# A change to a kernel

A Trainium2 kernel in Tile for eight cores. Each change is traced through the code before it is run; then its result is given, and at the end why.

## The inputs

From the reference program:

~~~python
D_MODEL = 2048
BATCH = 1
SEQ = 512
DEPTH = 1
CONV_WIDTH = D_MODEL // 2
CONV_KERNEL = 31
SSM_WIDTH = D_MODEL // 2
SSM_GROUP = 16
SSM_GROUPS = SSM_WIDTH // SSM_GROUP
SSM_STATE = 64
N_BRANCHES = 2
IN_WIDTH = 2 * CONV_WIDTH + SSM_WIDTH + N_BRANCHES * D_MODEL
PEER_HEADS = 8
PEER_KEYS = 128
PEER_EXPERTS = PEER_KEYS * PEER_KEYS
PEER_QDIM = 256
PEER_HALF = PEER_QDIM // 2
PEER_TOPK = 16
PEER_TOKEN_BLOCK = 128
RMS_EPS = 1e-6
LN_EPS = 1e-5
DT_MIN = 1e-3
DT_MAX = 1e-1
kernel_name = "hybrid_conv_s5_peer_block"
~~~

The reference program's inputs, by name, type and shape, before any split over the cores:

~~~text
x: bfloat16 [1, 512, 2048]
norm_mix: bfloat16 [1, 2048]
w_in: bfloat16 [1, 2048, 7168]
b_gate: bfloat16 [1, 4096]
conv_w_dw: bfloat16 [1, 31, 1024]
conv_b_dw: bfloat16 [1, 1024]
conv_ln_g: bfloat16 [1, 1024]
conv_ln_b: bfloat16 [1, 1024]
conv_w_out: bfloat16 [1, 1024, 2048]
ssm_a_re: bfloat16 [1, 64, 64]
ssm_a_im: bfloat16 [1, 64, 64]
ssm_log_dt: bfloat16 [1, 64]
ssm_b_re: bfloat16 [1, 64, 64, 16]
ssm_b_im: bfloat16 [1, 64, 64, 16]
ssm_c_re: bfloat16 [1, 64, 16, 64]
ssm_c_im: bfloat16 [1, 64, 16, 64]
ssm_d: bfloat16 [1, 1024]
ssm_w_val: bfloat16 [1, 1024, 2048]
ssm_w_gate: bfloat16 [1, 1024, 2048]
w_out: bfloat16 [1, 2048, 2048]
norm_ffn: bfloat16 [1, 2048]
peer_w_q: bfloat16 [1, 2048, 2048]
peer_sub_keys: bfloat16 [1, 8, 2, 128, 128]
peer_u: bfloat16 [1, 16384, 2048]
peer_v: bfloat16 [1, 16384, 2048]
norm_final: bfloat16 [2048]
~~~

## The kernel

This version passes the check below. Parts that the changes do not touch are left out, as marked.

~~~python
import math
import concourse.bass as bass
import concourse.tile as tile
from concourse import mybir
F32 = mybir.dt.float32
BF = mybir.dt.bfloat16
I32 = mybir.dt.int32
ALU = mybir.AluOpType
ACTF = mybir.ActivationFunctionType
AX = mybir.AxisListType
ALL = ("core_a", "core_b", "hbm")
GROUPS = [list(range(8))]
def input_shard_spec():
    c2 = (None, None, ALL)
    c1 = (None, ALL)
    return {
        "conv_w_dw": c2,
        "conv_b_dw": c1,
        "conv_ln_g": c1,
        "conv_ln_b": c1,
        "conv_w_out": c2,
        "ssm_a_re": (None, ALL, None),
# ... lines 23 to 38 left out
def kernel(tc, ins, outs):
    nc = tc.nc
    out = outs[0]
    pid = nc.partition_id()
    from contextlib import ExitStack
    st = ExitStack()
    with st:
        big = st.enter_context(tc.tile_pool(name="big", bufs=1))
        cst = st.enter_context(tc.tile_pool(name="cst", bufs=1))
        wk = st.enter_context(tc.tile_pool(name="wk", bufs=1))
        ps = st.enter_context(tc.tile_pool(name="ps", bufs=1, space=bass.MemoryType.PSUM))
        def B(name, shape, dt, off):
            return big.tile(shape, dt, name=name, offset=off)
        def acc(dt=F32, shape=None):
            return ps.tile(shape or [128, 512], dt, name="acc", tag="acc", bufs=4)
        def sd(dt=F32, shape=None):
            return ps.tile(shape or [128, 512], dt, name="sd", tag="sd", bufs=2)
        def tpb(shape, dt=BF):
            return ps.tile(shape, dt, name="tpb", tag="tpb", bufs=2)
        def work(dt=F32, shape=None):
            return wk.tile(shape or [128, 512], dt, name="work", tag="work", bufs=6)
        def ag(o, i, pattern="R p f -> S p R f", rearr=False):
            with tc.collective(replica_groups=GROUPS, shared_outs=[o], sems=1) as cc:
                (recv,) = cc.sems
                kw = {"rearrange": pattern} if rearr else {"repeat": pattern}
                inc = cc.remote_dma_broadcast_einops(o, i, remote_sem=recv, **kw)
                cc.wait_inc(recv, inc, acquire=[o])
        ET = mybir.EngineType
        st.enter_context(tc.manual_schedule(engines={ET.PE, ET.DVE, ET.Activation}))
        V, S, T, G = nc.vector, nc.scalar, nc.tensor, nc.gpsimd
        identb = cst.tile([128, 128], BF, name="identb")
        identf = cst.tile([128, 128], F32, name="identf")
        onesf = cst.tile([128, 128], F32, name="onesf")
        G.memset(identf[:], 1.0)
        G.affine_select(out=identf[:], in_=identf[:], pattern=[[-1, 128]], compare_op=ALU.is_equal,
                        fill=0.0, base=0, channel_multiplier=1)
        V.tensor_copy(identb[:], identf[:])
        V.memset(onesf[:], 1.0)
        x_sb = B("x_sb", [128, 4, 2048], BF, 110592)
        xv = ins["x"][0].rearrange("(t p) d -> p t d", p=128)
        w_in = B("w_in", [128, 16, 896], BF, 36864)
        wv = ins["w_in"][0].rearrange("(k p) n -> p k n", p=128)
        def load_x(dc):
            nc.sync.dma_start(out=x_sb[:, :, dc * 512:(dc + 1) * 512], in_=xv[:, :, dc * 512:(dc + 1) * 512])
        def load_w(o, n, b0, hh):
            nc.sync.dma_start(out=w_in[:, hh * 8:hh * 8 + 8, o:o + n],
                              in_=wv[:, hh * 8:hh * 8 + 8, bass.ds(pid * n + b0, n)])
        a_raw = cst.tile([8, 2, 64], BF, name="a_raw")
        ldt = cst.tile([8, 1], BF, name="ldt")
        nc.gpsimd.dma_start(out=ldt[:], in_=ins["ssm_log_dt"][0].unsqueeze(1))
        for i, nm in enumerate(("ssm_a_re", "ssm_a_im")):
            nc.gpsimd.dma_start(out=a_raw[:, i], in_=ins[nm][0])
        braw = cst.tile([128, 2, 4, 16], BF, name="braw")
        for i, nm in enumerate(("ssm_b_re", "ssm_b_im")):
            nc.gpsimd.dma_start(out=braw[:, i], in_=ins[nm][0].rearrange("(P g) n h -> (g n) P h", g=2))
        vr1 = cst.tile([16, 128], BF, name="vr1")
        nc.scalar.dma_start(out=vr1[:], in_=ins["norm_mix"][0].rearrange("(k p) -> k p", p=128))
        load_x(0)
        load_x(1)
        load_w(0, 128, 0, 0)
        load_x(2)
        load_w(0, 128, 0, 1)
        load_x(3)
        for hh in range(2):
            load_w(128, 128, 1024, hh)
        vr = cst.tile([33, 128], BF, name="vr")
        nc.scalar.dma_start(out=vr[0:31, :], in_=ins["conv_w_dw"][0])
        nc.scalar.dma_start(out=vr[31:32, :], in_=ins["conv_b_dw"][:, :])
        nc.scalar.dma_start(out=vr[32:33, :], in_=ins["conv_ln_g"][:, :])
        vr2 = cst.tile([8, 128], BF, name="vr2")
        nc.sync.dma_start(out=vr2[0:1, :], in_=ins["conv_ln_b"][:, :])
        nc.sync.dma_start(out=vr2[1:2, :], in_=ins["ssm_d"][:, :])
        nc.sync.dma_start(out=vr2[2:4, :], in_=ins["norm_ffn"][0].rearrange("(k p) -> k p", p=128))
        craw = cst.tile([128, 2, 64], BF, name="craw")
        for i, nm in enumerate(("ssm_c_re", "ssm_c_im")):
            nc.sync.dma_start(out=craw[:, i], in_=ins[nm][0].rearrange("g h n -> (g h) n"))
        for hh in range(2):
            load_w(256, 128, 2048, hh)
        for o, b0 in ((384, 3072), (640, 5120)):
            for hh in range(2):
                load_w(o, 256, b0, hh)
        wb3 = B("wb3", [128, 3, 8, 256], BF, 81920)
        for i, nm in enumerate(("conv_w_out", "ssm_w_val", "ssm_w_gate")):
            nc.sync.dma_start(out=wb3[:, i], in_=ins[nm][0].rearrange("(k p) n -> p k n", p=128))
        xo = B("xo", [128, 4, 256], BF, 157696)
        nc.sync.dma_start(out=xo[:], in_=xv[:, :, bass.ds(pid * 256, 256)])
        w_out = B("w_out", [128, 16, 256], BF, 94208)
        nc.sync.dma_start(out=w_out[:], in_=ins["w_out"][0].rearrange("(k p) n -> p k n", p=128))
        w_q = B("w_q", [128, 16, 256], BF, 102400)
        nc.sync.dma_start(out=w_q[:], in_=ins["peer_w_q"][0].rearrange("(k p) n -> p k n", p=128))
        kraw = cst.tile([128, 2, 128], BF, name="kraw")
        nc.sync.dma_start(out=kraw[:], in_=ins["peer_sub_keys"][0, 0].rearrange("c n d -> n c d"))
        iok = cst.tile([128, 64], F32, name="iok")
        G.iota(iok[:], pattern=[[1, 64]], base=0, channel_multiplier=0, allow_small_or_imprecise_dtypes=True)
        glu = cst.tile([128, 544], BF, name="glu")
        G.memset(glu[:, 0:30], 0.0)
        npow = 9
        XB = B("XB", [128, 2, 8, 4, 32], BF, 0)
        XC = B("XC", [128, 2, npow, 4, 32], BF, 4096)
        G.memset(XB[:].rearrange("p a b c d -> p (a b c d)").bitcast(F32), 0.0)
        G.memset(XC[:].rearrange("p a b c d -> p (a b c d)").bitcast(F32), 0.0)
        pm = cst.tile([128, 4], F32, name="pm")
        G.memset(pm[:], 0.0)
        for P in range(4):
            G.memset(pm[32 * P:32 * P + 32, P:P + 1], 1.0)
        bgv = ins["b_gate"][0].rearrange("(b k p) -> b k p", b=2, p=128)
        for i in range(2):
            nc.gpsimd.dma_start(out=vr2[4 + 2 * i:6 + 2 * i, :], in_=bgv[i, bass.ds(pid * 2, 2), :])
        def run(*chains):
            for i in range(max(len(c) for c in chains)):
                for c in chains:
                    if i < len(c):
                        c[i]()
        def rsqrt_steps(dst, src, n):
            hx = wk.tile([128, n], F32, name="hx", tag="hx", bufs=2)
            ti = wk.tile([128, n], I32, name="ti", tag="ti", bufs=2)
            yv = wk.tile([128, n], F32, name="yv", tag="yv", bufs=2)
# ... lines 156 to 167 left out
            ]
        def rsqrt(dst, src, n):
            run(rsqrt_steps(dst, src, n))
        pend = []
        def rep_fin():
            r, p = pend.pop(0)
            V.tensor_copy(r[:], p[:])
        def rep_dg(v4):
            dg = work()
            for tt in range(4):
                V.tensor_scalar(dg[:, tt * 128:(tt + 1) * 128], identf[:], v4[:, tt:tt + 1], None, op0=ALU.mult)
            return dg
        def rep_mm(dg, dst=None):
            p = sd()
            T.matmul(p[:], onesf[:], dg[:], start=True, stop=True)
            r = dst if dst is not None else work()
            pend.append((r, p))
            return r
        def rep_rows(v4, dst=None, fin=True):
            r = rep_mm(rep_dg(v4), dst)
            if fin:
                rep_fin()
            return r
        vec = cst.tile([128, 64], F32, name="vec")
        tpv = tpb([128, 16])
        T.transpose(tpv[:], vr1[:], identb[0:16, 0:16])
        V.tensor_copy(vec[:, 0:16], tpv[:])
        xgT = B("xgT", [128, 16, 512], BF, 20480)
        ss = cst.tile([128, 4, 4], F32, name="ss")
        rs = cst.tile([128, 4], F32, name="rs")
        rrep = cst.tile([128, 512], F32, name="rrep")
        diag = B("diag", [128, 31, 128], BF, 143360)
        pa = acc()
        def x_T(dc):
            for k in range(dc * 4, dc * 4 + 4):
                tp = tpb([128, 512])
                for tt in range(4):
                    T.transpose(tp[:, tt * 128:(tt + 1) * 128], x_sb[:, tt, k * 128:(k + 1) * 128], identb[:])
                V.tensor_scalar(xgT[:, k, :], tp[:], vec[:, k:k + 1], None, op0=ALU.mult)
        def x_sq(dc):
            for tt in range(4):
                junk = wk.tile([128, 512], BF, name="junk", tag="junk", bufs=1)
                S.activation(junk[:], x_sb[:, tt, dc * 512:(dc + 1) * 512], ACTF.Square, accum_out=ss[:, tt, dc:dc + 1])
        def mm_in(p, o, k0, k1):
            for k in range(k0, k1):
                T.matmul(p[:], w_in[:, k, o:o + 128], xgT[:, k, :], start=(k == 0), stop=(k == 15))
        def mk_diag(E, k0, k1):
            n = k1 - k0
            E.tensor_tensor(diag[:, k0:k1, :], identb[:].unsqueeze(1).broadcast_to([128, n, 128]),
                            vec[:, 16 + k0:16 + k1].unsqueeze(2).broadcast_to([128, n, 128]), op=ALU.mult)
        MAGIC = 12582912.0
        TWO_PI = 6.2831850
        x_T(0)
        x_sq(0)
        x_T(1)
        x_sq(1)
        dt8 = cst.tile([8, 1], F32, name="dt8")
        S.activation(dt8[:], ldt[:], ACTF.Exp)
        mm_in(pa, 0, 0, 8)
        ldA = cst.tile([8, 4, 2, 64], F32, name="ldA")
        a2 = a_raw[:].unsqueeze(2).broadcast_to([8, 2, 2, 64])
        V.tensor_copy(ldA[:, 0:2], a2)
        V.tensor_scalar(ldA[:, 2:4], a2, dt8[:], None, op0=ALU.mult)
        x_T(2)
        x_sq(2)
        tpv2 = tpb([128, 33])
        T.transpose(tpv2[:], vr[:], identb[0:33, 0:33])
        V.tensor_copy(vec[:, 16:49], tpv2[:])
        pa_t = sd(F32, [128, 4, 8])
        for i in range(4):
            T.transpose(pa_t[:, i, :], ldA[:, i].rearrange("g d n -> g (d n)"), identf[0:8, 0:8])
        la = cst.tile([128, 4, 4], F32, name="la")
        for g2 in range(2):
            V.tensor_copy(la[g2 * 64:(g2 + 1) * 64],
                          pa_t[g2 * 64:(g2 + 1) * 64].rearrange("p i (P g) -> p i P g", g=2)[:, :, :, g2])
        lam = la[:, 0:2]
        mm_in(pa, 0, 8, 12)
        mk = cst.tile([128, 4, npow], F32, name="mk")
        ang = B("ang", [128, 588], F32, 15872)
        rnd = B("rnd", [128, 588], F32, 73728)
        turn = cst.tile([128, 4], F32, name="turn")
        turn8 = cst.tile([128, 4], F32, name="turn8")
        t8r = cst.tile([128, 4], F32, name="t8r")
        V.tensor_tensor(mk[:], la[:, 2].unsqueeze(2).broadcast_to([128, 4, npow]),
                        iok[:, 0:npow].unsqueeze(1).broadcast_to([128, 4, npow]), op=ALU.mult)
        V.tensor_scalar(turn[:], la[:, 3], 1.0 / (2 * math.pi), None, op0=ALU.mult)
        V.tensor_scalar(turn8[:], la[:, 3], 8.0 / (2 * math.pi), None, op0=ALU.mult)
        V.tensor_tensor(ang[:, 0:36].rearrange("p (a b) -> p a b", a=4), turn[:].unsqueeze(2).broadcast_to([128, 4, npow]),
                        iok[:, 0:npow].unsqueeze(1).broadcast_to([128, 4, npow]), op=ALU.mult)
        V.tensor_scalar(t8r[:], turn8[:], MAGIC, MAGIC, op0=ALU.add, op1=ALU.subtract)
        V.tensor_scalar(ang[:, 72:76], turn[:], 0.5, None, op0=ALU.mult)
        V.tensor_tensor(turn8[:], turn8[:], t8r[:], op=ALU.subtract)
        V.tensor_scalar(ang[:, 36:72], ang[:, 0:36], 0.25, None, op0=ALU.add)
        V.tensor_tensor(ang[:, 76:332].rearrange("p (a b) -> p a b", a=4), turn8[:].unsqueeze(2).broadcast_to([128, 4, 64]),
                        iok[:].unsqueeze(1).broadcast_to([128, 4, 64]), op=ALU.mult)
        mk_diag(G, 16, 24)
        mk_diag(G, 24, 31)
        S.activation(mk[:], mk[:], ACTF.Exp)
        x_T(3)
        x_sq(3)
        mm_in(pa, 0, 12, 16)
        pg = acc()
        mm_in(pg, 128, 0, 16)
        V.tensor_scalar(ang[:, 332:588], ang[:, 76:332], 0.25, None, op0=ALU.add)
        V.tensor_scalar(rnd[:], ang[:], MAGIC, MAGIC, op0=ALU.add, op1=ALU.subtract)
        V.tensor_tensor(ang[:], ang[:], rnd[:], op=ALU.subtract)
        S.activation(ang[:], ang[:], ACTF.Sin, scale=TWO_PI)
        V.tensor_reduce(rs[:], ss[:], axis=AX.X, op=ALU.add)
        sk = ang[:, 0:36].rearrange("p (a b) -> p a b", a=4)
        ck = ang[:, 36:72].rearrange("p (a b) -> p a b", a=4)
        sh = ang[:, 72:76]
        sinb = ang[:, 76:332].rearrange("p (a b) -> p a b", a=4)
        cosb = ang[:, 332:588].rearrange("p (a b) -> p a b", a=4)
        hs = cst.tile([128, 8, 4], F32, name="hs")
        V.tensor_scalar(rs[:], rs[:], 1.0 / 2048, 1e-6, op0=ALU.mult, op1=ALU.add)
        tt_ = V.tensor_tensor
        M_, A_, S_ = ALU.mult, ALU.add, ALU.subtract
# ... lines 285 to 293 left out
        wkr = cst.tile([128, 4, 8], F32, name="wkr")
        wki = cst.tile([128, 4, 8], F32, name="wki")
        t8 = cst.tile([128, 4, 8], F32, name="t8")
        t8b = cst.tile([128, 4, 8], F32, name="t8b")
# ... lines 298 to 318 left out
        rep_fin()
        ga = work()
        gg = work()
        V.tensor_tensor(gg[:], pg[:], rrep[:], op=ALU.mult)
        S.activation(gg[:], gg[:], ACTF.Sigmoid)
        V.tensor_tensor(ga[:], pa[:], rrep[:], op=ALU.mult)
        run([
            lambda: tt_(wkr[:], ck[:, :, 0:8], frb, op=M_),
            lambda: tt_(t8[:], sk[:, :, 0:8], fib, op=M_),
            lambda: tt_(wkr[:], wkr[:], t8[:], op=S_),
        ], [
            lambda: tt_(wki[:], ck[:, :, 0:8], fib, op=M_),
            lambda: tt_(t8b[:], sk[:, :, 0:8], frb, op=M_),
            lambda: tt_(wki[:], wki[:], t8b[:], op=A_),
        ])
        mk_diag(V, 0, 8)
        mk_diag(V, 8, 16)
        V.tensor_tensor(glu[:, 30:542], ga[:], gg[:], op=ALU.mult)
        pct = sd(BF, [128, 2, 128])
        crd = cst.tile([128, 2, 2, 64], BF, name="crd")
        G.tensor_copy(crd[:], craw[:].unsqueeze(2).broadcast_to([128, 2, 2, 64]))
        for i in range(2):
            T.transpose(pct[:, i], crd[:, i].rearrange("p d n -> p (d n)"), identb[:])
        pu = acc()
        mm_in(pu, 256, 0, 16)
        cm = cst.tile([128, 2, 4, 16], F32, name="cm")
        for g2 in range(2):
            V.tensor_copy(cm[g2 * 64:(g2 + 1) * 64],
                          pct[g2 * 64:(g2 + 1) * 64].rearrange("p i (P g h) -> p i P g h", g=2, h=16)[:, :, :, g2, :])
        tq = [B(f"tq{i}", [128, npow, 4, 16], F32, 65536 + i * 2304 if i < 3 else 76288) for i in range(4)]
        def cplx(d, nk, ar, ai, b, neg_im):
            ar, ai = (v.rearrange("p P k -> p k P").unsqueeze(3).broadcast_to([128, nk, 4, 16]) for v in (ar, ai))
            br, bi = (b[:, i].unsqueeze(1).broadcast_to([128, nk, 4, 16]) for i in range(2))
            tA, tB, tC, tD = (t[:, 0:nk] for t in tq)
            G.tensor_tensor(tA, ar, br, op=ALU.mult)
            G.tensor_tensor(tB, ai, bi, op=ALU.mult)
            V.tensor_tensor(tC, ar, bi, op=ALU.mult)
            V.tensor_tensor(tD, ai, br, op=ALU.mult)
            for g2 in range(2):
                hp = slice(g2 * 64, (g2 + 1) * 64)
                hc = slice(g2 * 16, (g2 + 1) * 16)
                G.tensor_tensor(d[hp, 0, :, :, hc], tA[hp], tB[hp], op=ALU.subtract)
                if neg_im:
                    V.scalar_tensor_tensor(d[hp, 1, :, :, hc], tC[hp], -1.0, tD[hp], op0=ALU.mult, op1=ALU.subtract)
                else:
                    V.tensor_tensor(d[hp, 1, :, :, hc], tC[hp], tD[hp], op=ALU.add)
        cplx(XB, 8, wkr[:], wki[:], braw, False)
        ujm = cst.tile([128, 8, 64], BF, name="ujm")
        V.tensor_tensor(ujm[:].rearrange("p j c -> p c j"), pu[:].rearrange("p (c j) -> p c j", j=8),
                        rrep[:].rearrange("p (c j) -> p c j", j=8), op=ALU.mult)
        uP = B("uP", [128, 4, 8, 64], BF, 151552)
        for P in range(4):
            V.tensor_scalar(uP[:, P], ujm[:], pm[:, P:P + 1], None, op0=ALU.mult)
        cplx(XC, 9, ck, sk, cm, True)
        r8 = B("r8", [128, 2, 4, 64], F32, 18432)
        G.memset(r8[:], 1.0)
        for comp in range(2):
            G.tensor_tensor(r8[:, comp], r8[:, comp], mk[:, :, 8:9].broadcast_to([128, 4, 64]), op=ALU.mult)
        G.memset(r8[:, :, :, 0:1], 0.0)
        KT = B("KT", [128, 8, 128], BF, 13824)
        G.memset(KT[:].rearrange("p a b -> p (a b)").bitcast(F32), 0.0)
        pc = acc()
        for k in range(31):
            T.matmul(pc[:], diag[:, k, :], glu[:, k:k + 512], start=(k == 0), stop=(k == 30))
        y = B("y", [128, 512], F32, 149504)
        ysq = wk.tile([128, 512], BF, name="ysq", tag="junk", bufs=1)
        S.activation(ysq[:], pc[:], ACTF.Square, bias=vec[:, 47:48])
        yb = wk.tile([128, 512], BF, name="yb", tag="m", bufs=2)
        V.tensor_scalar(yb[:], pc[:], vec[:, 47:48], None, op0=ALU.add)
        S.activation(y[:], pc[:], ACTF.Identity, bias=vec[:, 47:48])
        XBT = B("XBT", [128, 2, 8, 128], BF, 9728)
        for comp in range(2):
            for kh in range(2):
                tp = tpb([128, 4, 128])
                for k4 in range(4):
                    T.transpose(tp[:, k4], XB[:, comp, kh * 4 + k4].rearrange("p a b -> p (a b)"), identb[:])
                (S.copy if kh else V.tensor_copy)(XBT[:, comp, kh * 4:kh * 4 + 4, :], tp[:])
        pst = sd(shape=[128, 2, 4])
        onesb = cst.tile([128, 1], BF, name="onesb")
        V.memset(onesb[:], 1.0)
        for i, src in enumerate((yb, ysq)):
            for tt in range(4):
                T.matmul(pst[:, i, tt:tt + 1], src[:, tt * 128:(tt + 1) * 128], onesb[:], start=True, stop=True)
        stl = cst.tile([128, 8], F32, name="stl")
        V.tensor_copy(stl[:], pst[:].rearrange("p a b -> p (a b)"))
        sta = cst.tile([128, 8, 8], F32, name="sta")
        ag(sta[:], stl[:])
        px = sd(shape=[128, 2, 4, 64])
        for comp in range(2):
            for j in range(8):
                T.matmul(px[:, comp], XBT[:, comp, 7 - j, :], uP[:, :, j, :], start=(j == 0), stop=(j == 7))
        tpv3 = tpb([128, 8])
        T.transpose(tpv3[:], vr2[:], identb[0:8, 0:8])
        V.tensor_copy(vec[:, 49:57], tpv3[:])
        pk = sd(shape=[128, 8, 32])
        for P in range(4):
            for comp in range(2):
                T.matmul(pk[32 * P:32 * P + 32], XB[:, comp, 0, P, :], XC[:, comp, 0:8, P, :],
                         start=(comp == 0), stop=(comp == 1), tile_position=(0, 32 * P))
        for P in range(4):
            S.copy(KT[32 * P:32 * P + 32, :, 32 * P:32 * P + 32], pk[32 * P:32 * P + 32])
        gt = B("gt", [128, 4, 512], F32, 110592)
        sg = B("sg", [128, 4, 512], BF, 143360)
        def gate_mm(i):
            p = acc()
            mm_in(p, 384 + i * 128, 0, 16)
            return p
        def gate_fin(i, p):
            V.tensor_tensor(gt[:, i], p[:], rrep[:], op=ALU.mult)
        def gate_act(i):
            S.activation(sg[:, i], gt[:, i], ACTF.Sigmoid, bias=vec[:, 53 + i:54 + i])
        g0 = gate_mm(0)
        ta = work(shape=[128, 2, 4, 64])
        tb = work(shape=[128, 2, 4, 64])
        xt = work(shape=[128, 2, 4, 64])
        for comp in range(2):
            V.tensor_tensor(ta[:, comp], px[:, comp], cosb, op=ALU.mult)
            V.tensor_tensor(tb[:, comp], px[:, comp], sinb, op=ALU.mult)
        V.tensor_tensor(xt[:, 0], ta[:, 0], tb[:, 1], op=ALU.add)
        V.tensor_tensor(xt[:, 1], ta[:, 1], tb[:, 0], op=ALU.subtract)
        wst = work(shape=[128, 2, 4, 64])
        V.tensor_tensor_scan(wst[:].rearrange("p a b c -> p (a b c)"), r8[:].rearrange("p a b c -> p (a b c)"),
                             xt[:].rearrange("p a b c -> p (a b c)"), 0.0, op0=ALU.mult, op1=ALU.add)
        sts = cst.tile([128, 8], F32, name="sts")
        m2 = cst.tile([128, 3, 4], F32, name="m2")
        ta2 = work(shape=[128, 2, 4, 64])
        tb2 = work(shape=[128, 2, 4, 64])
        spv = cst.tile([128, 2, 4, 68], BF, name="spv")
        V.memset(spv[:, :, :, 0:1], 0.0)
# ... lines 448 to 452 left out
        ] + rsqrt_steps(m2[:, 0], m2[:, 2], 4), [
            lambda: tt_(ta2[:, 0], wst[:, 0], cosb, op=M_),
            lambda: tt_(tb2[:, 0], wst[:, 0], sinb, op=M_),
            lambda: tt_(ta2[:, 1], wst[:, 1], cosb, op=M_),
            lambda: tt_(tb2[:, 1], wst[:, 1], sinb, op=M_),
            lambda: tt_(spv[:, 0, :, 1:65], ta2[:, 0], tb2[:, 1], op=S_),
            lambda: tt_(spv[:, 1, :, 1:65], ta2[:, 1], tb2[:, 0], op=A_),
        ])
        dgl = rep_dg(m2[:, 0])
        V.scalar_tensor_tensor(m2[:, 1], sts[:, 0:4], -1.0 / 1024, m2[:, 0], op0=M_, op1=M_)
        dgm = rep_dg(m2[:, 1])
        g1 = gate_mm(1)
        rl = rep_mm(dgl)
        rep_fin()
        ml = rep_mm(dgm)
        V.tensor_tensor(y[:], y[:], rl[:], op=ALU.mult)
        V.tensor_tensor(y[:], y[:], pend.pop(0)[1][:], op=ALU.add)
        ys = cst.tile([128, 512], BF, name="ys")
        S.activation(ys[:], y[:], ACTF.Silu, scale=vec[:, 48:49], bias=vec[:, 49:50])
        ysT = B("ysT", [128, 8, 512], BF, 126976)
        ag(ysT[:], ys[:])
        dsk = cst.tile([128, 128], BF, name="dsk")
        V.tensor_scalar(dsk[:], identf[:], vec[:, 50:51], None, op0=ALU.mult)
        py = sd(shape=[128, 8, 64])
        for k in range(8):
            T.matmul(py[:, k:8, :], KT[:, k, :], ujm[:, 0:8 - k, :], start=(k == 0), stop=False)
        for P in range(4):
            for j in range(8):
                for comp in range(2):
                    T.matmul(py[32 * P:32 * P + 32, j, :], XC[:, comp, j + 1, P, :], spv[:, comp, P, 0:64],
                             start=False, stop=False,
                             tile_position=(0, 32 * P), skip_group_check=True)
        T.matmul(py[:], dsk[:], ujm[:], start=False, stop=True)
        z = cst.tile([128, 512], BF, name="z")
        S.activation(z[:].rearrange("p (c j) -> p j c", j=8), py[:], ACTF.Gelu_apprx_tanh)
        zT = B("zT", [128, 8, 512], BF, 126976 + 8192)
        ag(zT[:], z[:])
        g2_ = gate_mm(2)
        gate_fin(0, g0)
        gate_fin(1, g1)
        xr = B("xr", [128, 2, 512], BF, 147456)
        for j in range(2):
            tp = tpb([128, 512])
            for tt in range(4):
                T.transpose(tp[:, tt * 128:(tt + 1) * 128], xo[:, tt, j * 128:(j + 1) * 128], identb[:])
            V.tensor_copy(xr[:, j], tp[:])
        keysT = cst.tile([128, 2, 128], F32, name="keysT")
        tpk = tpb([128, 2, 128])
        for c in range(2):
            T.transpose(tpk[:, c], kraw[:, c], identb[:])
        V.tensor_copy(keysT[:], tpk[:])
        g3 = gate_mm(3)
        gate_fin(2, g2_)
        for i in range(3):
            gate_act(i)
        gate_fin(3, g3)
        gate_act(3)
        ioi = cst.tile([128, 128], I32, name="ioi")
        G.iota(ioi[:], pattern=[[1, 128]], base=0, channel_multiplier=0)
        codes = cst.tile([128, 50], I32, name="codes")
# ... lines 513 to 517 left out
        io16 = cst.tile([128, 16], BF, name="io16")
        G.tensor_copy(io16[:], ioi[:, 0:16])
        ohio = cst.tile([128, 128, 8], BF, name="ohio")
# ... lines 521 to 523 left out
        G.affine_select(out=selT[:], in_=selT[:], pattern=[[-1, 896]], compare_op=ALU.is_equal,
                        fill=0.0, base=384, channel_multiplier=1)
        sel = cst.tile([128, 4, 64], BF, name="sel")
        for tt in range(4):
            G.tensor_copy(sel[:, tt], selT[:, bass.ds(pid * 64 + (384 - 128 * tt), 64)])
        UT = []
# ... lines 530 to 546 left out
        def fill(n):
            for _ in range(n):
                next(ugen, None)
        def br(i, zz, j):
            p = acc()
            for k in range(8):
                T.matmul(p[:], wb3[:, i, k, j * 128:(j + 1) * 128], zz[:, k, :], start=(k == 0), stop=(k == 7))
            return p
# ... lines 555 to 562 left out
        for j in range(2):
# ... lines 564 to 571 left out
            m = wk.tile([128, 512], BF, name="m", tag="m", bufs=2)
# ... lines 573 to 579 left out
        def out_mm(jj, j):
            for r in range(8):
                T.matmul(px1[j][:], w_out[:, 2 * r + jj, j * 128:(j + 1) * 128], mTs[jj][:, r, :],
                         start=False, stop=(jj == 1 and r == 7))
# ... lines 584 to 588 left out
        x1gT = []
        sqs = []
        for j in range(2):
            out_mm(1, j)
            fill(1)
            x1g = wk.tile([128, 512], BF, name="x1g", tag="m", bufs=2)
            V.tensor_scalar(x1g[:], px1[j][:], vec[:, 51 + j:52 + j], None, op0=ALU.mult)
            t = B(f"x1gT{j}", [128, 8, 512], BF, 126976 + j * 8192)
            ag(t[:], x1g[:])
            x1gT.append(t)
            sq = work()
            S.activation(sq[:], px1[j][:], ACTF.Square)
            sqs.append(sq)
            S.copy(x1T[:, j], px1[j][:])
        fill(2)
        pst2 = sd(shape=[128, 2, 4])
        for j in range(2):
            for tt in range(4):
                T.matmul(pst2[:, j, tt:tt + 1], sqs[j][:, tt * 128:(tt + 1) * 128], onesf[:, 0:1], start=True, stop=True)
        st2 = cst.tile([128, 8], F32, name="st2")
        V.tensor_copy(st2[:], pst2[:].rearrange("p a b -> p (a b)"))
        st2a = cst.tile([128, 8, 8], F32, name="st2a")
        ag(st2a[:], st2[:])
        x1tok = cst.tile([128, 4, 256], F32, name="x1tok")
        for tt in range(4):
            tp = sd(shape=[128, 256])
            for j in range(2):
                T.transpose(tp[:, j * 128:(j + 1) * 128], x1T[:, j, tt * 128:(tt + 1) * 128], identf[:])
# ... lines 617 to 619 left out
        def q_mm(jj, c):
            for r in range(8):
                T.matmul(pq[c][:], w_q[:, 2 * r + jj, c * 128:(c + 1) * 128], x1gT[jj][:, r, :],
                         start=(jj == 0 and r == 0), stop=(jj == 1 and r == 7))
# ... lines 624 to 627 left out
        rs2 = cst.tile([128, 4], F32, name="rs2")
# ... lines 629 to 631 left out
        rrep2 = cst.tile([128, 512], F32, name="rrep2")
# ... lines 633 to 644 left out
        for tt in range(4):
            V.tensor_scalar(sS[:, tt], pss[tt // 2][:, tt % 2], rs2[:, tt:tt + 1], None, op0=ALU.mult)
        W = B("W", [128, 16, 512], BF, 81920)
        def u_mm(l):
            p = acc()
            for jj in range(2):
                for r in range(8):
                    T.matmul(p[:], UT[l][:, 2 * r + jj, :], x1gT[jj][:, r, :],
                             start=(jj == 0 and r == 0), stop=(jj == 1 and r == 7))
            return p
        def u_fin(l, p):
            t = work()
            V.tensor_tensor(t[:], p[:], rrep2[:], op=ALU.mult)
            S.activation(W[:, l], t[:], ACTF.Gelu_apprx_tanh)
# ... lines 659 to 666 left out
        top = cst.tile([128, 4, 2, 16], F32, name="top")
        for tt in range(4):
            for c in range(2):
                V.max(top[:, tt, c, 0:8], sS[:, tt, c])
                s2 = wk.tile([128, 128], F32, name="s2", tag="s2", bufs=2)
                V.match_replace(s2[:], top[:, tt, c, 0:8], sS[:, tt, c], -3.0e38)
                V.max(top[:, tt, c, 8:16], s2[:])
        idi = cst.tile([128, 4, 2, 16], I32, name="idi")
        V.tensor_scalar(idi[:], top[:].bitcast(I32), 127, None, op0=ALU.bitwise_and)
        idf = cst.tile([128, 4, 2, 16], BF, name="idf")
        V.tensor_copy(idf[:], idi[:])
        cand = cst.tile([128, 4, 50], F32, name="cand")
# ... lines 679 to 687 left out
        best = cst.tile([128, 4, 16], F32, name="best")
        for tt in range(4):
            V.max(best[:, tt, 0:8], cand[:, tt])
            c2 = wk.tile([128, 50], F32, name="c2", tag="c2", bufs=2)
            V.match_replace(c2[:], best[:, tt, 0:8], cand[:, tt], -3.0e38)
            V.max(best[:, tt, 8:16], c2[:])
        ab = cst.tile([128, 2, 4, 16], I32, name="ab")
# ... lines 695 to 697 left out
        abf = cst.tile([128, 2, 4, 16], BF, name="abf")
        V.tensor_copy(abf[:], ab[:])
        negm = cst.tile([128, 4], F32, name="negm")
        V.tensor_scalar(negm[:], best[:, :, 0], -1.0, None, op0=ALU.mult)
        ex = cst.tile([128, 4, 16], F32, name="ex")
        zz = cst.tile([128, 4], F32, name="zz")
        for tt in range(4):
            S.activation(ex[:, tt], best[:, tt], ACTF.Exp, bias=negm[:, tt:tt + 1], accum_out=zz[:, tt:tt + 1])
        V.reciprocal(zz[:], zz[:])
        pl = cst.tile([128, 4, 3, 16], BF, name="pl")
        V.tensor_tensor(pl[:, :, 2], ex[:], zz[:].unsqueeze(2).broadcast_to([128, 4, 16]), op=ALU.mult)
        for c in range(2):
# ... lines 710 to 714 left out
            red = wk.tile([128, 4, 16], F32, name="red", tag="red", bufs=1)
# ... lines 716 to 732 left out
        idxT = cst.tile([128, 3, 64], BF, name="idxT")
# ... lines 734 to 761 left out
        def w_mul(l):
            wl = W[:, l].rearrange("p (r j) -> p r j", r=8)
            V.tensor_tensor(wl, wl, Gr[:, :, l, :], op=ALU.mult)
# ... lines 765 to 769 left out
        VT = []
# ... lines 771 to 774 left out
        gfo = cst.tile([128, 256], BF, name="gfo")
        nc.sync.dma_start(out=gfo[:], in_=ins["norm_final"][bass.ds(pid * 256, 256)].unsqueeze(0).broadcast_to([128, 256]))
        ov = out[0].rearrange("(t p) d -> t p d", p=128)
        fs = cst.tile([128, 4], F32, name="fs")
        def post(tt):
            sm = wk.tile([128, 256], F32, name="sm", tag="sm", bufs=1)
# ... lines 781 to 789 left out
            x2 = wk.tile([128, 258], BF, name="x2", tag="x2", bufs=2)
            V.tensor_tensor(x2[:, 0:256], sm[:], gfo[:], op=ALU.mult)
            jk = work(shape=[128, 256])
            sq2 = wk.tile([128, 1], F32, name="sq2", tag="sq2", bufs=2)
# ... lines 794 to 798 left out
            rf = wk.tile([128, 1], F32, name="rf", tag="rf", bufs=2)
# ... lines 800 to 806 left out
        for tt in range(4):
# ... lines 808 to 821 left out
~~~

## The check

Each version is built for the chip and then run in the instruction-level simulator with its race detector on. The run must end, and the outputs must be finite and agree with the reference within bounds. A version can fail by a data race, a semaphore race, a deadlock, NaN or inf, wrong values, a read of memory that it has not written, or a refusal by the build. The simulator fills memory that was never written with NaN and refuses most reads of bytes that still belong to an earlier tile. Tile gives a tile its slot at its first write; tiles of one tag take their slots in the order in which the code first writes them, while other ready work may be reordered; a deadlock over slots is found when the kernel is built.

## Change 1, to the kernel above

~~~diff
--- before.py
+++ after.py
@@ -66,6 +66,8 @@
         ET = mybir.EngineType
         st.enter_context(tc.manual_schedule(engines={ET.PE, ET.DVE, ET.Activation}))
         V, S, T, G = nc.vector, nc.scalar, nc.tensor, nc.gpsimd
+        dz = B("dz", [128, 512], BF, 18432)
+        V.memset(dz[:], 0.0)
         identb = cst.tile([128, 128], BF, name="identb")
         identf = cst.tile([128, 128], F32, name="identf")
         onesf = cst.tile([128, 128], F32, name="onesf")
@@ -74,15 +76,18 @@
                         fill=0.0, base=0, channel_multiplier=1)
         V.tensor_copy(identb[:], identf[:])
         V.memset(onesf[:], 1.0)
+        warm = acc()
+        for _ in range(7):
+            T.matmul(warm[:], dz[:, 0:128], dz[:], start=True, stop=True)
         x_sb = B("x_sb", [128, 4, 2048], BF, 110592)
         xv = ins["x"][0].rearrange("(t p) d -> p t d", p=128)
         w_in = B("w_in", [128, 16, 896], BF, 36864)
-        wv = ins["w_in"][0].rearrange("(k p) n -> p k n", p=128)
+        w_in_v = ins["w_in"][0].rearrange("(k p) n -> p k n", p=128)
         def load_x(dc):
             nc.sync.dma_start(out=x_sb[:, :, dc * 512:(dc + 1) * 512], in_=xv[:, :, dc * 512:(dc + 1) * 512])
         def load_w(o, n, b0, hh):
             nc.sync.dma_start(out=w_in[:, hh * 8:hh * 8 + 8, o:o + n],
-                              in_=wv[:, hh * 8:hh * 8 + 8, bass.ds(pid * n + b0, n)])
+                              in_=w_in_v[:, hh * 8:hh * 8 + 8, bass.ds(pid * n + b0, n)])
         a_raw = cst.tile([8, 2, 64], BF, name="a_raw")
         ldt = cst.tile([8, 1], BF, name="ldt")
         nc.gpsimd.dma_start(out=ldt[:], in_=ins["ssm_log_dt"][0].unsqueeze(1))
@@ -105,6 +110,8 @@
         nc.scalar.dma_start(out=vr[0:31, :], in_=ins["conv_w_dw"][0])
         nc.scalar.dma_start(out=vr[31:32, :], in_=ins["conv_b_dw"][:, :])
         nc.scalar.dma_start(out=vr[32:33, :], in_=ins["conv_ln_g"][:, :])
+        for hh in range(2):
+            load_w(256, 128, 2048, hh)
         vr2 = cst.tile([8, 128], BF, name="vr2")
         nc.sync.dma_start(out=vr2[0:1, :], in_=ins["conv_ln_b"][:, :])
         nc.sync.dma_start(out=vr2[1:2, :], in_=ins["ssm_d"][:, :])
@@ -112,8 +119,6 @@
         craw = cst.tile([128, 2, 64], BF, name="craw")
         for i, nm in enumerate(("ssm_c_re", "ssm_c_im")):
             nc.sync.dma_start(out=craw[:, i], in_=ins[nm][0].rearrange("g h n -> (g h) n"))
-        for hh in range(2):
-            load_w(256, 128, 2048, hh)
         for o, b0 in ((384, 3072), (640, 5120)):
             for hh in range(2):
                 load_w(o, 256, b0, hh)
@@ -137,10 +142,13 @@
         XC = B("XC", [128, 2, npow, 4, 32], BF, 4096)
         G.memset(XB[:].rearrange("p a b c d -> p (a b c d)").bitcast(F32), 0.0)
         G.memset(XC[:].rearrange("p a b c d -> p (a b c d)").bitcast(F32), 0.0)
-        pm = cst.tile([128, 4], F32, name="pm")
-        G.memset(pm[:], 0.0)
-        for P in range(4):
-            G.memset(pm[32 * P:32 * P + 32, P:P + 1], 1.0)
+        G4 = B("G4", [128, 4, 540], BF, 143360)
+        G.memset(G4[:, :, 0:28], 0.0)
+        I4 = cst.tile([128, 32], BF, name="I4")
+        for j in range(4):
+            G.tensor_copy(I4[32 * j:32 * j + 32, :], identb[32 * j:32 * j + 32, 32 * j:32 * j + 32])
+        wv = cst.tile([128, 8, 4], F32, name="wv")
+        G.memset(wv[:], 0.0)
         bgv = ins["b_gate"][0].rearrange("(b k p) -> b k p", b=2, p=128)
         for i in range(2):
             nc.gpsimd.dma_start(out=vr2[4 + 2 * i:6 + 2 * i, :], in_=bgv[i, bass.ds(pid * 2, 2), :])
@@ -196,7 +204,7 @@
         ss = cst.tile([128, 4, 4], F32, name="ss")
         rs = cst.tile([128, 4], F32, name="rs")
         rrep = cst.tile([128, 512], F32, name="rrep")
-        diag = B("diag", [128, 31, 128], BF, 143360)
+        DG = B("DG", [128, 8, 4, 32], BF, 151552)
         pa = acc()
         def x_T(dc):
             for k in range(dc * 4, dc * 4 + 4):
@@ -211,10 +219,6 @@
         def mm_in(p, o, k0, k1):
             for k in range(k0, k1):
                 T.matmul(p[:], w_in[:, k, o:o + 128], xgT[:, k, :], start=(k == 0), stop=(k == 15))
-        def mk_diag(E, k0, k1):
-            n = k1 - k0
-            E.tensor_tensor(diag[:, k0:k1, :], identb[:].unsqueeze(1).broadcast_to([128, n, 128]),
-                            vec[:, 16 + k0:16 + k1].unsqueeze(2).broadcast_to([128, n, 128]), op=ALU.mult)
         MAGIC = 12582912.0
         TWO_PI = 6.2831850
         x_T(0)
@@ -223,6 +227,15 @@
         x_sq(1)
         dt8 = cst.tile([8, 1], F32, name="dt8")
         S.activation(dt8[:], ldt[:], ACTF.Exp)
+        tpv2 = tpb([128, 33])
+        T.transpose(tpv2[:], vr[:], identb[0:33, 0:33])
+        V.tensor_copy(vec[:, 16:49], tpv2[:])
+        for P in range(4):
+            for j in range(4):
+                m0 = 1 if j == 0 else 0
+                k0 = 4 * m0 + j - 1
+                G.tensor_copy(wv[32 * j:32 * j + 32, m0:8, P],
+                              vec[32 * P:32 * P + 32, 16 + k0:16 + k0 + 4 * (7 - m0) + 1:4])
         mm_in(pa, 0, 0, 8)
         ldA = cst.tile([8, 4, 2, 64], F32, name="ldA")
         a2 = a_raw[:].unsqueeze(2).broadcast_to([8, 2, 2, 64])
@@ -230,9 +243,7 @@
         V.tensor_scalar(ldA[:, 2:4], a2, dt8[:], None, op0=ALU.mult)
         x_T(2)
         x_sq(2)
-        tpv2 = tpb([128, 33])
-        T.transpose(tpv2[:], vr[:], identb[0:33, 0:33])
-        V.tensor_copy(vec[:, 16:49], tpv2[:])
+        mm_in(pa, 0, 8, 12)
         pa_t = sd(F32, [128, 4, 8])
         for i in range(4):
             T.transpose(pa_t[:, i, :], ldA[:, i].rearrange("g d n -> g (d n)"), identf[0:8, 0:8])
@@ -241,7 +252,6 @@
             V.tensor_copy(la[g2 * 64:(g2 + 1) * 64],
                           pa_t[g2 * 64:(g2 + 1) * 64].rearrange("p i (P g) -> p i P g", g=2)[:, :, :, g2])
         lam = la[:, 0:2]
-        mm_in(pa, 0, 8, 12)
         mk = cst.tile([128, 4, npow], F32, name="mk")
         ang = B("ang", [128, 588], F32, 15872)
         rnd = B("rnd", [128, 588], F32, 73728)
@@ -260,11 +270,11 @@
         V.tensor_scalar(ang[:, 36:72], ang[:, 0:36], 0.25, None, op0=ALU.add)
         V.tensor_tensor(ang[:, 76:332].rearrange("p (a b) -> p a b", a=4), turn8[:].unsqueeze(2).broadcast_to([128, 4, 64]),
                         iok[:].unsqueeze(1).broadcast_to([128, 4, 64]), op=ALU.mult)
-        mk_diag(G, 16, 24)
-        mk_diag(G, 24, 31)
-        S.activation(mk[:], mk[:], ACTF.Exp)
         x_T(3)
         x_sq(3)
+        S.activation(mk[:], mk[:], ACTF.Exp)
+        V.tensor_tensor(DG[:], I4[:].unsqueeze(1).unsqueeze(1).broadcast_to([128, 8, 4, 32]),
+                        wv[:].unsqueeze(3).broadcast_to([128, 8, 4, 32]), op=ALU.mult)
         mm_in(pa, 0, 12, 16)
         pg = acc()
         mm_in(pg, 128, 0, 16)
@@ -322,6 +332,7 @@
         V.tensor_tensor(gg[:], pg[:], rrep[:], op=ALU.mult)
         S.activation(gg[:], gg[:], ACTF.Sigmoid)
         V.tensor_tensor(ga[:], pa[:], rrep[:], op=ALU.mult)
+        V.tensor_tensor(glu[:, 30:542], ga[:], gg[:], op=ALU.mult)
         run([
             lambda: tt_(wkr[:], ck[:, :, 0:8], frb, op=M_),
             lambda: tt_(t8[:], sk[:, :, 0:8], fib, op=M_),
@@ -331,16 +342,21 @@
             lambda: tt_(t8b[:], sk[:, :, 0:8], frb, op=M_),
             lambda: tt_(wki[:], wki[:], t8b[:], op=A_),
         ])
-        mk_diag(V, 0, 8)
-        mk_diag(V, 8, 16)
-        V.tensor_tensor(glu[:, 30:542], ga[:], gg[:], op=ALU.mult)
-        pct = sd(BF, [128, 2, 128])
         crd = cst.tile([128, 2, 2, 64], BF, name="crd")
         G.tensor_copy(crd[:], craw[:].unsqueeze(2).broadcast_to([128, 2, 2, 64]))
+        pct = sd(BF, [128, 2, 128])
         for i in range(2):
             T.transpose(pct[:, i], crd[:, i].rearrange("p d n -> p (d n)"), identb[:])
         pu = acc()
-        mm_in(pu, 256, 0, 16)
+        mm_in(pu, 256, 0, 10)
+        pgs = [acc(), acc(), acc(), sd()]
+        for j in range(4):
+            for P in range(4):
+                T.matmul(pgs[P][32 * j:32 * j + 32, :], identb[32 * P:32 * P + 32, 32 * P:32 * P + 32],
+                         glu[32 * P:32 * P + 32, 27 + j:539 + j], start=True, stop=True, tile_position=(32 * P, 32 * j))
+        mm_in(pu, 256, 10, 16)
+        for P in range(4):
+            (S.copy if P % 2 else V.tensor_copy)(G4[:, P, 28:540], pgs[P][:])
         cm = cst.tile([128, 2, 4, 16], F32, name="cm")
         for g2 in range(2):
             V.tensor_copy(cm[g2 * 64:(g2 + 1) * 64],
@@ -357,7 +373,7 @@
             for g2 in range(2):
                 hp = slice(g2 * 64, (g2 + 1) * 64)
                 hc = slice(g2 * 16, (g2 + 1) * 16)
-                G.tensor_tensor(d[hp, 0, :, :, hc], tA[hp], tB[hp], op=ALU.subtract)
+                (V if g2 else G).tensor_tensor(d[hp, 0, :, :, hc], tA[hp], tB[hp], op=ALU.subtract)
                 if neg_im:
                     V.scalar_tensor_tensor(d[hp, 1, :, :, hc], tC[hp], -1.0, tD[hp], op0=ALU.mult, op1=ALU.subtract)
                 else:
@@ -366,9 +382,6 @@
         ujm = cst.tile([128, 8, 64], BF, name="ujm")
         V.tensor_tensor(ujm[:].rearrange("p j c -> p c j"), pu[:].rearrange("p (c j) -> p c j", j=8),
                         rrep[:].rearrange("p (c j) -> p c j", j=8), op=ALU.mult)
-        uP = B("uP", [128, 4, 8, 64], BF, 151552)
-        for P in range(4):
-            V.tensor_scalar(uP[:, P], ujm[:], pm[:, P:P + 1], None, op0=ALU.mult)
         cplx(XC, 9, ck, sk, cm, True)
         r8 = B("r8", [128, 2, 4, 64], F32, 18432)
         G.memset(r8[:], 1.0)
@@ -378,14 +391,39 @@
         KT = B("KT", [128, 8, 128], BF, 13824)
         G.memset(KT[:].rearrange("p a b -> p (a b)").bitcast(F32), 0.0)
         pc = acc()
-        for k in range(31):
-            T.matmul(pc[:], diag[:, k, :], glu[:, k:k + 512], start=(k == 0), stop=(k == 30))
+        for m in range(8):
+            for P in range(4):
+                T.matmul(pc[32 * P:32 * P + 32, :], DG[:, m, P, :], G4[:, P, 4 * m:4 * m + 512],
+                         start=(m == 0), stop=(m == 7), tile_position=(0, 32 * P), skip_group_check=True)
         y = B("y", [128, 512], F32, 149504)
+        S.activation(y[:], pc[:], ACTF.Identity, bias=vec[:, 47:48])
         ysq = wk.tile([128, 512], BF, name="ysq", tag="junk", bufs=1)
-        S.activation(ysq[:], pc[:], ACTF.Square, bias=vec[:, 47:48])
+        S.activation(ysq[:], y[:], ACTF.Square)
         yb = wk.tile([128, 512], BF, name="yb", tag="m", bufs=2)
-        V.tensor_scalar(yb[:], pc[:], vec[:, 47:48], None, op0=ALU.add)
-        S.activation(y[:], pc[:], ACTF.Identity, bias=vec[:, 47:48])
+        V.tensor_copy(yb[:], y[:])
+        gt = B("gt", [128, 4, 512], F32, 110592)
+        sg = B("sg", [128, 4, 512], BF, 143360)
+        def gate_mm(i, k0=0, k1=16, p=None):
+            if p is None:
+                p = acc()
+            mm_in(p, 384 + i * 128, k0, k1)
+            return p
+        def gate_fin(i, p):
+            V.tensor_tensor(gt[:, i], p[:], rrep[:], op=ALU.mult)
+        def gate_act(i):
+            S.activation(sg[:, i], gt[:, i], ACTF.Sigmoid, bias=vec[:, 53 + i:54 + i])
+        g0 = gate_mm(0, 0, 8)
+        pst = sd(shape=[128, 2, 4])
+        onesb = cst.tile([128, 1], BF, name="onesb")
+        G.memset(onesb[:], 1.0)
+        for i, src in enumerate((yb, ysq)):
+            for tt in range(4):
+                T.matmul(pst[:, i, tt:tt + 1], src[:, tt * 128:(tt + 1) * 128], onesb[:], start=True, stop=True)
+        stl = cst.tile([128, 8], F32, name="stl")
+        V.tensor_copy(stl[:], pst[:].rearrange("p a b -> p (a b)"))
+        sta = cst.tile([128, 8, 8], F32, name="sta")
+        ag(sta[:], stl[:])
+        gate_mm(0, 8, 16, g0)
         XBT = B("XBT", [128, 2, 8, 128], BF, 9728)
         for comp in range(2):
             for kh in range(2):
@@ -393,41 +431,24 @@
                 for k4 in range(4):
                     T.transpose(tp[:, k4], XB[:, comp, kh * 4 + k4].rearrange("p a b -> p (a b)"), identb[:])
                 (S.copy if kh else V.tensor_copy)(XBT[:, comp, kh * 4:kh * 4 + 4, :], tp[:])
-        pst = sd(shape=[128, 2, 4])
-        onesb = cst.tile([128, 1], BF, name="onesb")
-        V.memset(onesb[:], 1.0)
-        for i, src in enumerate((yb, ysq)):
-            for tt in range(4):
-                T.matmul(pst[:, i, tt:tt + 1], src[:, tt * 128:(tt + 1) * 128], onesb[:], start=True, stop=True)
-        stl = cst.tile([128, 8], F32, name="stl")
-        V.tensor_copy(stl[:], pst[:].rearrange("p a b -> p (a b)"))
-        sta = cst.tile([128, 8, 8], F32, name="sta")
-        ag(sta[:], stl[:])
+        tpv3 = tpb([128, 8])
+        T.transpose(tpv3[:], vr2[:], identb[0:8, 0:8])
+        V.tensor_copy(vec[:, 49:57], tpv3[:])
+        g1 = gate_mm(1, 0, 8)
         px = sd(shape=[128, 2, 4, 64])
         for comp in range(2):
             for j in range(8):
-                T.matmul(px[:, comp], XBT[:, comp, 7 - j, :], uP[:, :, j, :], start=(j == 0), stop=(j == 7))
-        tpv3 = tpb([128, 8])
-        T.transpose(tpv3[:], vr2[:], identb[0:8, 0:8])
-        V.tensor_copy(vec[:, 49:57], tpv3[:])
+                for P in range(4):
+                    T.matmul(px[:, comp, P, :], XBT[32 * P:32 * P + 32, comp, 7 - j, :], ujm[32 * P:32 * P + 32, j, :],
+                             start=(j == 0), stop=(j == 7), tile_position=(32 * P, 0), skip_group_check=True)
         pk = sd(shape=[128, 8, 32])
         for P in range(4):
             for comp in range(2):
                 T.matmul(pk[32 * P:32 * P + 32], XB[:, comp, 0, P, :], XC[:, comp, 0:8, P, :],
                          start=(comp == 0), stop=(comp == 1), tile_position=(0, 32 * P))
+        gate_mm(1, 8, 16, g1)
         for P in range(4):
             S.copy(KT[32 * P:32 * P + 32, :, 32 * P:32 * P + 32], pk[32 * P:32 * P + 32])
-        gt = B("gt", [128, 4, 512], F32, 110592)
-        sg = B("sg", [128, 4, 512], BF, 143360)
-        def gate_mm(i):
-            p = acc()
-            mm_in(p, 384 + i * 128, 0, 16)
-            return p
-        def gate_fin(i, p):
-            V.tensor_tensor(gt[:, i], p[:], rrep[:], op=ALU.mult)
-        def gate_act(i):
-            S.activation(sg[:, i], gt[:, i], ACTF.Sigmoid, bias=vec[:, 53 + i:54 + i])
-        g0 = gate_mm(0)
         ta = work(shape=[128, 2, 4, 64])
         tb = work(shape=[128, 2, 4, 64])
         xt = work(shape=[128, 2, 4, 64])
@@ -461,7 +482,7 @@
         dgl = rep_dg(m2[:, 0])
         V.scalar_tensor_tensor(m2[:, 1], sts[:, 0:4], -1.0 / 1024, m2[:, 0], op0=M_, op1=M_)
         dgm = rep_dg(m2[:, 1])
-        g1 = gate_mm(1)
+        g2_ = gate_mm(2)
         rl = rep_mm(dgl)
         rep_fin()
         ml = rep_mm(dgm)
@@ -487,7 +508,6 @@
         S.activation(z[:].rearrange("p (c j) -> p j c", j=8), py[:], ACTF.Gelu_apprx_tanh)
         zT = B("zT", [128, 8, 512], BF, 126976 + 8192)
         ag(zT[:], z[:])
-        g2_ = gate_mm(2)
         gate_fin(0, g0)
         gate_fin(1, g1)
         xr = B("xr", [128, 2, 512], BF, 147456)
@@ -501,8 +521,8 @@
         for c in range(2):
             T.transpose(tpk[:, c], kraw[:, c], identb[:])
         V.tensor_copy(keysT[:], tpk[:])
+        gate_fin(2, g2_)
         g3 = gate_mm(3)
-        gate_fin(2, g2_)
         for i in range(3):
             gate_act(i)
         gate_fin(3, g3)
@@ -596,7 +616,7 @@
             t = B(f"x1gT{j}", [128, 8, 512], BF, 126976 + j * 8192)
             ag(t[:], x1g[:])
             x1gT.append(t)
-            sq = work()
+            sq = work(BF)
             S.activation(sq[:], px1[j][:], ACTF.Square)
             sqs.append(sq)
             S.copy(x1T[:, j], px1[j][:])
@@ -604,7 +624,7 @@
         pst2 = sd(shape=[128, 2, 4])
         for j in range(2):
             for tt in range(4):
-                T.matmul(pst2[:, j, tt:tt + 1], sqs[j][:, tt * 128:(tt + 1) * 128], onesf[:, 0:1], start=True, stop=True)
+                T.matmul(pst2[:, j, tt:tt + 1], sqs[j][:, tt * 128:(tt + 1) * 128], onesb[:], start=True, stop=True)
         st2 = cst.tile([128, 8], F32, name="st2")
         V.tensor_copy(st2[:], pst2[:].rearrange("p a b -> p (a b)"))
         st2a = cst.tile([128, 8, 8], F32, name="st2a")
~~~

### Trace

1. The hunks, in order.
 - `dz` at 18432, 1024 bytes, memset on V.
 - `warm`, an `acc` tile, gets seven matmuls; view `wv` becomes `w_in_v`.
 - `load_w(256, ...)` issues earlier.
 - `pm` goes; `G4` (143360, 4320 bytes), `I4` and an SBUF tile `wv` [128,8,4] arrive.
 - `diag` becomes `DG` (151552, 2048 bytes); `mk_diag` goes.
 - `tpv2` moves before `mm_in(pa, 0, 0, 8)`; 16 G copies fill `wv`.
 - `mm_in(pa, 0, 8, 12)` moves ahead of `pa_t`; `DG` is built on V.
 - The `glu` product moves up; `pgs` (three `acc`, one `sd`) takes shifted copies of `glu`; V and S copy them to `G4`.
 - In `cplx` one subtract goes to V; `uP` goes.
 - The convolution becomes 32 matmuls; `y`, `ysq`, `yb` are rewired.
 - The gate helpers, `pst`, `ag(sta)` and `tpv3` move; gates 0 and 1 are split.
 - `px` becomes 64 row-tiled matmuls; `gate_mm(2)` moves up.
 - `gate_fin(2)` goes before `gate_mm(3)`; `sq` becomes BF with `onesb`.

2. Does `dz` meet a live tile? It spans 18432 to 19456. `ang` ends at 15872 + 2352 = 18224, and `xgT` begins at 20480. `r8` reuses 18432, but only after the warm-up matmuls, and Tile orders the reuse. V writes `dz` whole before the matmul reads it.

3. Is `wv` the right object at each use? `load_w` now reads `w_in_v`, and the new `wv` is created later. No other printed line uses the view. `pm` and `uP` have no printed reader left.

4. Buffer spans. `G4` ends at 147680, `y` covers 149504 to 151552, and `DG` covers 151552 to 153600. `sg` and `xr` overlap `G4`, but their first writes are in `gate_act` and the `xr` copy, after the `pc` matmuls have read `G4`. `gt` overlaps `x_sb` and is first written in `gate_fin(0, g0)`, after the transposes and squares. Those spans are free.

5. Is the convolution right? `G4[32j+c, P, 28+t]` holds `glu[32P+c, 27+j+t]`. Tap block m reads column 4m+t, which is glu index 4m+j-1+t, so k = 4m+j-1. For j=0, m0=1 and k0=3, and the slice has 7 elements (k=3..27), leaving `wv[0:32, 0, :]` at its memset zero. For j=3, k0=2 and the slice has 8 elements, ending at k=30. Columns 0..27 stand for glu indices of at most 26+3 = 29, which are zero through `G.memset(glu[:, 0:30], 0.0)`. The last read ends at 28+512 = 540, the tile's width. The algebra holds.

6. The `wv` copies read partitions 32P and write 32j. Both starts are multiples of 32 and both sides are SBUF F32. The Trainium skill does not settle such a shifted copy on GpSimd, so no failure follows from it here.

7. Do the `pgs` matmuls collide in PSUM? They use `tile_position=(32 * P, 32 * j)` and write `pgs[P]`. Row tile P always goes to its own tile, hence its own bank; inside a bank, j selects different quadrants, so each `start=True` clears only its own quadrant. Three `acc` and one `sd` slots are needed. With `pu` live, `warm` is finished and `pa` and `pg` have been read by `ga` and `gg`, so three `acc` slots come free; `sd` holds `pct` plus the new tile. No cycle.

8. The `pc` matmuls use `tile_position=(0, 32 * P)`: the row position is the same, the quadrants differ, and `start` is at m=0 only. Each quadrant accumulates its own eight terms. Sound.

9. `px` is [128,2,4,64] F32, 2048 bytes per partition: exactly one bank. The new line is `T.matmul(px[:, comp, P, :], XBT[32 * P:32 * P + 32, comp, 7 - j, :], ujm[32 * P:32 * P + 32, j, :], ..., tile_position=(32 * P, 0), skip_group_check=True)`. Consecutive matmuls, P=0,1,2,3, sit in row tiles 0, 32, 64, 96, and each writes all 128 partitions of the same bank. Is there anything that orders them? The Trainium skill's PSUM page says that different row tiles may not access one PSUM bank at the same time, that software must synchronise them, and that two such writes into one bank × quadrant raise the collision error at four or more fp32 columns. Here there are 64 columns. The disjoint column ranges do not help, since the unit is bank × quadrant. All are on the PE queue, whose order is not enough across row tiles, and Tile adds no wait between these TensorE instructions, which write one tile. At the first trip (comp=0, j=0), P=0 and P=1 already conflict; the same holds at j=4 and at comp=1, j=7. The earlier code used full K=128 operands through `uP`, so this conflict is new.

10. Are the sums also wrong when the writes happen to be taken in order? The Trainium skill says `first_mm` clears the written bits of the whole bank over the quadrants written. At j=0, P=0 starts and sets bits on columns 0..63; P=1 starts and clears them, then P=2 and P=3 do likewise. After the trip only P=3's columns have bits. At j=1, P=0 has `start=False`, finds clear bits and overwrites, and so do P=1 and P=2. Their j=0 terms (`XBT[..., 7, :]`) are lost, while P=3 keeps all eight. From j=2 to j=7 everything adds. At comp=1 the starts clear comp 0's bits only after its last trip, which is harmless to it, but the same loss repeats. `skip_group_check=True` silences a check that could have spoken. The result is finite and wrong in `px`.

11. Remaining places. `pst` reads `yb` and `ysq` after their writes. `onesb` is written by G before its first use, and `sqs` in BF pairs with `onesb` in BF. `g0`, `g1`, `g2_` hold three `acc` slots before `gate_fin` frees them, and `gate_fin(2)` now precedes `gate_mm(3)`. `pk` waits on an `sd` slot freed by the `stl` copy. V's half of the `cplx` subtract reads tiles G has finished, ordered by Tile, with both inputs at partition 64. `onehot`, `post`, `rsqrt_steps` and `u_steps` are partly left out; the verdict does not rest on them.

12. Weighing. Two faults stand, both in the `px` loop. The bank conflict between row tiles exists on every schedule, since nothing orders the four matmuls, and it arises at the second `px` matmul. The lost j=0 terms show only when outputs are compared, and their size at the output is softened by later stages. The forecast is a failure through unordered PSUM accesses from different row tiles to one bank, with wrong values as the next most likely report should the detector accept queue order.

Verdict before the run: it fails with a data race (chance of passing: 6 in 100).

### Result

The version failed with a data race.

~~~text
concourse.bass_interp.WorkerRaceCondition: Worker process crashed during simulation: 1 (exit code 1), 2 (exit code 1), 3 (exit code 1), 4 (exit code 1), 5 (exit code 1), 6 (exit code 1), 7 (exit code 1), 8 (exit code 1)
Worker 1 raised bass_rust.PsumBankConflict: PSUM bank conflict (core 0): PE WRITE(sd_673) and the earlier PE WRITE(sd_673) both use PSUM bank 6, partitions 0-31, and nothing orders them: the earlier instruction is PE instruction #447 and engine PE is only synchronized with PE instructions through #419. PSUM collision: two Tensor Engine matmuls from different row tiles (stationary operands at SBUF partitions 0 and 32, tiling mode 32x128) write the same PSUM bank quadrant (partitions 0-127 and 0-127) without ordering. The PE array runs different row tiles of one tiling mode concurrently; on trn2 [cut]
Prior Instruction I-674 :  PE Matmult out=[dt.float32@sd_673_set:[[512, 128], [1, 64]]] in=[dt.bfloat16@ujm_542_set:[[512, 32], [1, 64]], dt.bfloat16@XBT_636_set+896:[[2048, 32], [1, 128]]] start_tensor_calc=True stop_tensor_calc=False tile_size=(32, 128) tile_position=(0, 0) ldweights=False  layer=timed_kernel
Current Instruction I-675 :  PE Matmult out=[dt.float32@sd_673_set+64:[[512, 128], [1, 64]]] in=[dt.bfloat16@ujm_542_set+16384:[[512, 32], [1, 64]], dt.bfloat16@XBT_636_set+66432:[[2048, 32], [1, 128]]] start_tensor_calc=True stop_tensor_calc=False tile_size=(32, 128) tile_position=(32, 0) ldweights=False  layer=timed_kernel
Prior Instruction Traceback:
File "kernel.py", line 442, in kernel
T.matmul(px[:, comp, P, :], XBT[32 * P:32 * P + 32, comp, 7 - j, :], ujm[32 * P:32 * P + 32, j, :],
~~~

## Trying a fix

Step 9 found this: I-674 at `tile_position=(0, 0)` and I-675 at `(32, 0)` write `sd_673`, bank 6, unordered. The text is cut after "on trn2". Each row tile needs its own bank, which also cures step 10's loss; `pgs` already has that, and no other printed place lacks it.

~~~diff
--- before.py
+++ after.py
@@ -436,10 +436,10 @@
         V.tensor_copy(vec[:, 49:57], tpv3[:])
         g1 = gate_mm(1, 0, 8)
-        px = sd(shape=[128, 2, 4, 64])
+        pxs = [acc(F32, [128, 2, 64]), acc(F32, [128, 2, 64]), sd(shape=[128, 2, 64]), tpb([128, 2, 64], F32)]
         for comp in range(2):
             for j in range(8):
                 for P in range(4):
-                    T.matmul(px[:, comp, P, :], XBT[32 * P:32 * P + 32, comp, 7 - j, :], ujm[32 * P:32 * P + 32, j, :],
-                             start=(j == 0), stop=(j == 7), tile_position=(32 * P, 0), skip_group_check=True)
+                    T.matmul(pxs[P][:, comp], XBT[32 * P:32 * P + 32, comp, 7 - j, :], ujm[32 * P:32 * P + 32, j, :],
+                             start=(j == 0), stop=(j == 7), tile_position=(32 * P, 0))
         pk = sd(shape=[128, 8, 32])
         for P in range(4):
@@ -454,6 +454,7 @@
         xt = work(shape=[128, 2, 4, 64])
         for comp in range(2):
-            V.tensor_tensor(ta[:, comp], px[:, comp], cosb, op=ALU.mult)
-            V.tensor_tensor(tb[:, comp], px[:, comp], sinb, op=ALU.mult)
+            for P in range(4):
+                V.tensor_tensor(ta[:, comp, P], pxs[P][:, comp], cosb[:, P], op=ALU.mult)
+                V.tensor_tensor(tb[:, comp, P], pxs[P][:, comp], sinb[:, P], op=ALU.mult)
         V.tensor_tensor(xt[:, 0], ta[:, 0], tb[:, 1], op=ALU.add)
         V.tensor_tensor(xt[:, 1], ta[:, 1], tb[:, 0], op=ALU.subtract)
~~~

Each row tile now writes one bank alone, and in it comp 1 starts only after comp 0 has stopped. The slots suffice: `g0` and `g1` leave two of four `acc`, `pk` gets the second `sd`, and `tpv3` leaves one `tpb`. The reads on V free them before `gate_mm(2)` needs a third. What remains is the risk of a later fault, such as values or races, that the abort hid; it looks small. Chance of passing: 84 in 100.

The patched version passed the check.

The run confirms that the patched version has no unordered bank writes and agrees with the reference; it was not run on a chip. The patch cures the fault and adds no order between row tiles, and it passes without `skip_group_check=True` in that loop. It gives up an overlap: two `acc` slots now hold `px` sums, so `gate_mm(2)` waits for V to read one of them. V makes 16 reads where it made four. No printed line shows another place to mend.

## Why change 1 failed

The deciding rule is in the PSUM skill page and the message alike: different row tiles of one tiling mode may not write one bank quadrant without ordering. PE queue order is not an ordering here. The first kernel was protected by `uP`, whose masked operand used all 128 rows, so there was one row tile.

The chip would report it too: the PSUM page measured error 1004 for such pairs at four or more fp32 columns, and here there are 64.

The trace in hindsight. The forecast was right: step 9 decided it and named the pair that collides. Steps 7 and 8, on `pgs` and `pc`, hold.

Step 11 calls `onehot` and `u_steps` partly left out, but neither name stands in any printed line; nothing rests on them.

Step 10's second fault follows from the PSUM page's bank-wide `first_mm` clear. It was not run, since the simulation stopped first. The patched version lacks it: each tile of `pxs` takes the writes of one row tile, and `comp=1` starts after `comp=0` has ended.

Two remarks are guesses: in step 10 that `skip_group_check=True` "silences a check that could have spoken", and in step 12 that the loss is "softened by later stages". The results settle neither; that the patched loop passes without the flag says nothing of the failing one. Step 6's shifted copies stand unchanged in the patched version, so the check accepts them.

To carry over. When a full-height matmul is split into row tiles with `tile_position=(32 * P, 0)`, check that no two row tiles write the same PSUM bank quadrant without ordering between them; a bank for each row tile is enough. Disjoint columns of one bank quadrant neither prevent the collision nor keep one group's `start=True` from clearing another group's written bits.
